# A change to a kernel

A Trainium2 kernel in raw Bass. Each change is traced through the code before it is run; then its result is given, and at the end why.

## The inputs

From the reference program:

~~~python
D_MODEL = 1024
BATCH = 1
SEQ = 512
DEPTH = 2
DEC_BATCH = 1
DEC_SEQ = 32
PAST_LEN = 128
CHUNK = 64
N_EVEN = (DEPTH + 1) // 2
N_ODD = DEPTH // 2
EPS = 1e-6
NEG_INF = -1e30
A_WIDTH = D_MODEL // 2
A_CONV = 3
B_HEADS = 8
B_KV_HEADS = 2
B_HEAD_DIM = 64
IDX_HEADS = 8
IDX_DIM = 32
TOPK_MAX = 256
Q_BLOCK = 128
REL_BUCKETS = 32
REL_MAX_DIST = 128
RNN_WIDTH = D_MODEL
RNN_BLOCKS = 8
RNN_BLOCK = RNN_WIDTH // RNN_BLOCKS
C_CONV = 4
RG_C = 8.0
MEM_LEN = 256
X_HEADS = 4
X_HEAD_DIM = D_MODEL // X_HEADS
D_FF = 2816
F_CONV = 3
EVEN_SIZES = (A_WIDTH, A_WIDTH, A_WIDTH, B_HEADS * B_HEAD_DIM, B_KV_HEADS * B_HEAD_DIM,
              B_KV_HEADS * B_HEAD_DIM, IDX_HEADS * IDX_DIM, IDX_DIM, IDX_HEADS)
EVEN_IN = 3 * A_WIDTH + B_HEADS * B_HEAD_DIM + 2 * B_KV_HEADS * B_HEAD_DIM + IDX_HEADS * IDX_DIM + IDX_DIM + IDX_HEADS
EVEN_OUT = A_WIDTH + B_HEADS * B_HEAD_DIM
kernel_name = "hybrid_streaming_conv_dsa_rglru_step"
~~~

The reference program's inputs, by name, type and shape:

~~~text
x_prompt: float32 [1, 512, 1024]
x_sample: float32 [1, 32, 1024]
cache_b_k: float32 [1, 1, 128, 2, 64]
cache_b_v: float32 [1, 1, 128, 2, 64]
cache_b_kidx: float32 [1, 1, 128, 32]
state_a_conv: float32 [1, 1, 2, 512]
state_c_conv: float32 [1, 1, 3, 1024]
state_c_h: float32 [1, 1, 1024]
state_ffn_conv: float32 [2, 1, 2, 2816]
cache_mem_k: float32 [2, 1, 256, 4, 256]
cache_mem_v: float32 [2, 1, 256, 4, 256]
mem_prompt: float32 [1, 256, 1024]
rel_table: float32 [32, 8]
g_mix: float32 [2, 1024]
w_in_even: float32 [1, 1024, 2600]
a_conv_w: float32 [1, 3, 512]
b_q_norm: float32 [1, 64]
b_k_norm: float32 [1, 64]
w_out_even: float32 [1, 1024, 1024]
w_in_odd: float32 [1, 1024, 2048]
c_conv_w: float32 [1, 4, 1024]
c_conv_b: float32 [1, 1024]
c_w_a: float32 [1, 8, 128, 128]
c_b_a: float32 [1, 1024]
c_w_i: float32 [1, 8, 128, 128]
c_b_i: float32 [1, 1024]
c_lambda: float32 [1, 1024]
w_out_odd: float32 [1, 1024, 1024]
g_mem: float32 [2, 1024]
g_x: float32 [2, 1024]
w_xq: float32 [2, 1024, 1024]
w_xk: float32 [2, 1024, 1024]
w_xv: float32 [2, 1024, 1024]
x_q_norm: float32 [2, 256]
x_k_norm: float32 [2, 256]
w_xo: float32 [2, 1024, 1024]
g_ffn: float32 [2, 1024]
w_up: float32 [2, 1024, 5632]
f_conv_w: float32 [2, 3, 2816]
f_conv_b: float32 [2, 2816]
w_down: float32 [2, 2816, 1024]
~~~

## The kernel

This version passes the check below. Parts that the changes do not touch are left out, as marked.

~~~python
import math
from contextlib import ExitStack
import numpy as np
import concourse.bass as bass
# ... lines 5 to 13 stand in the diff
HEADS, HD, IDX_HEADS, IDX_DIM = 8, 64, 8, 32
XHEADS, MEM = 4, 256
FF_T, HALF_T = 22, 11
KEYS = PROMPT + PAST + SAMPLE
# ... lines 18 to 36 left out
A_TILES = 4
EVEN_HEAD = 9
# ... lines 39 to 50 left out
C0, T0, COLS = {}, {}, []
_c = _t = 0
for _name, _n, _cols in PHASES:
    C0[_name], T0[_name] = _c, _t
# ... lines 55 to 57 left out
N_CHUNKS, N_EVICTS = _c, _t
# ... lines 59 to 64 left out
QTILES = [(128 * j, 128, 0, 128 * (j + 1), 0 if j == 0 else 16) for j in range(4)] + [(SS, SAMPLE, PROMPT, PAST + SAMPLE, 5)]
# ... lines 66 to 83 left out
        self.base, self.local = 0, 0
# ... lines 85 to 89 left out
        self.base, self.local = self.saved + i * per_turn, 0
    def leave(self, turns):
        assert self.local == self.per_turn, (self.local, self.per_turn)
        self.base, self.local = self.saved + turns * self.per_turn, 0
def build(nc, a, o, scratch, bands):
    ctx = ExitStack()
    with ctx:
        def at(name, shape, dt, offset):
            return nc.alloc_sbuf_tensor_at(name, shape, dt, offset=offset)
# ... lines 99 to 103 left out
        def pack(start, limit, items):
            out = []
            for name, shape, dt in items:
                out.append(at(name, shape, dt, start))
                start += size(shape, dt)
            assert start <= limit, (items[0][0], start, limit)
            return out
        tile_b = size([P, T], F32)
        X_AT = 16512
        XHL_AT = X_AT + KT * T * 4
        HHL_AT = XHL_AT + 2 * KT * T * 4
        HALF_B = size([P, HALF_T, T], F32)
        W_AT = HHL_AT + 2 * HALF_B
        C_AT = W_AT + 6 * CHUNK_MAX * 4
        END = 229344
        X = at("X", [P, KT, T], F32, X_AT)
        XH, XL = pack(XHL_AT, HHL_AT, [("XH", [P, KT, T], F32R), ("XL", [P, KT, T], F32R)])
        HH, HL = pack(HHL_AT, W_AT, [("HH", [P, HALF_T, T], F32R), ("HL", [P, HALF_T, T], F32R)])
        HTAIL, LTAIL = HHL_AT + KT * T * 4, HHL_AT + HALF_B + KT * T * 4
# ... lines 123 to 130 left out
        M_AT = C_AT + sum(size(s, d) for _, s, d in consts)
        RSTD, PR, CST, CSTB, RM, RMC, SP, NSP, SPT, HB, GQ, FST, AST, CSTATE, HST, STAT = pack(C_AT, M_AT, consts)
        IDENT, ONES_D, ONES_X, ONES_B = (CST[:, 128 * i:128 * i + 128] for i in range(4))
        S_AT = M_AT + 4 * 8192
        MK, MV, CK, CV = pack(M_AT, S_AT, [("MK", [P, 8, MEM], F32), ("MV", [P, 2, D], F32), ("CK", [P, 8, MEM], F32),
                                           ("CV", [P, 2, D], F32)])
        MRAW = at("MRAW", [P, 8, MEM], F32, M_AT)
        SQ, SQA, STD = pack(S_AT, END, [("SQ", [P, 2, T], F32), ("SQA", [P, T], F32), ("STD", [P, T], F32)])
        S2 = S_AT + size([P, 2, T], F32) + 2 * tile_b
        IQ, KI, WQ = pack(M_AT + 8192, M_AT + 2 * 8192, [("IQ", [P, 2, T], F32), ("KI", [P, KEYS], F32), ("WQ", [P, 5, 8], F32)])
        QT, KTT, VF, VT, SC, MB, M8 = pack(S2, END, [
            ("QT", [P, 4, T], F32), ("KTT", [P, KEYS], F32), ("VF", [P, T], F32), ("VT", [P, 6, P], F32),
            ("SC", [P, 1312], F32), ("MB", [P, 1440], BF16), ("M8", [P, 8], F32)])
        EB = at("EB", [P, 8, 512], F32, M_AT + 2 * 8192)
# ... lines 145 to 152 stand in the diff
        MH = [at("MH0", [P, 8, MEM], F32R, HHL_AT + A_TILES * T * 4), at("MH1", [P, 8, MEM], F32R, M_AT + 2 * 8192)]
        ML = [at("ML0", [P, 8, MEM], F32R, HHL_AT + HALF_B + A_TILES * T * 4), at("ML1", [P, 8, MEM], F32R, M_AT + 3 * 8192)]
# ... lines 155 to 166 stand in the diff
        PS = nc.alloc_psum_tensor("PS", [P, 2, 2, 512], F32)
        AX = nc.alloc_psum_tensor("AX", [P, 4, 512], F32)
        PSB = PS[:].rearrange("p s h n -> p (s h) n")
        def score_bank(s, h):
            return PS[:, s % 2, h, :] if s else AX[:, 2 + h, :]
        def sem(name):
            return ctx.enter_context(nc.semaphore(name))
        raw_landed = [sem("raw_landed0"), sem("raw_landed1")]
        hi_done, lo_done, chunk_done, evicted = sem("hi_done"), sem("lo_done"), sem("chunk_done"), sem("evicted")
        par_landed, cst_landed, bias_in_landed = sem("par_landed"), sem("cst_landed"), sem("bias_in_landed")
# ... lines 177 to 183 stand in the diff
        msq_ready, msum_ready, mssq_mm, mstd_ready = sem("msq_ready"), sem("msum_ready"), sem("mssq_mm"), sem("mstd_ready")
        rmt_done, rmc_ready, mh_ready, ml_ready = sem("rmt_done"), sem("rmc_ready"), sem("mh_ready"), sem("ml_ready")
        band_mm, band_vec, ki_ready, wt_done, wq_ready = sem("band_mm"), sem("band_vec"), sem("ki_ready"), sem("wt_done"), sem("wq_ready")
        vt_mm, vt_ready, idx_mm, relu_done, idx_sum = sem("vt_mm"), sem("vt_ready"), sem("idx_mm"), sem("relu_done"), sem("idx_sum")
        r2_ready, yc_tap = sem("r2_ready"), sem("yc_tap")
        mb_ready, yc_ready, yh_even, yl_even = sem("mb_ready"), sem("yc_ready"), sem("yh_even"), sem("yl_even")
        qk_done, lg_ready, exp_done, p_ready = sem("qk_done"), sem("lg_ready"), sem("exp_done"), sem("p_ready")
        pt_done, pt_read, pv_done = sem("pt_done"), sem("pt_read"), sem("pv_done")
        xs_done, xnm, xexp, xp, xt_done = sem("xs_done"), sem("xnm"), sem("xexp"), sem("xp"), sem("xt_done")
        xt_read, xpv_done, xyh, xyl = sem("xt_read"), sem("xpv_done"), sem("xyh"), sem("xyl")
        gb_ready, gconv0, gconv, gelu_done = sem("gb_ready"), sem("gconv0"), sem("gconv"), sem("gelu_done")
        hh_ready, hl_ready = sem("hh_ready"), sem("hl_ready")
        lam_a, lam_v, rconv0, rx_ready = sem("lam_a"), sem("lam_v"), sem("rconv0"), sem("rx_ready")
        rxh, rxl, gates_read = sem("rxh"), sem("rxl"), sem("gates_read")
        ig_used, decay_ready, root_ready, scanned, last_kept = sem("ig_used"), sem("decay_ready"), sem("root_ready"), sem("scanned"), sem("last_kept")
        gelu2, ry, ryh, ryl = sem("gelu2"), sem("ry"), sem("ryh"), sem("ryl")
        k1_sq, k1_sum, k1_mm, k1_std, k1_out = sem("k1_sq"), sem("k1_sum"), sem("k1_mm"), sem("k1_std"), sem("k1_out")
        def par(name, i=0, n=1):
            if isinstance(i, int):
                return PR[:, PAR[name][0] + i:PAR[name][0] + i + n]
            return PR[:, bass.ds(i + PAR[name][0], n)]
        def logits(u):
            return LG[u % 6 // 3][:, u % 3, :]
        def halves(ap):
            return ap.rearrange("p (h n) -> p h n", h=2)
# ... lines 209 to 213 left out
        def _(sp):
# ... lines 215 to 264 left out
            for l in range(DEPTH):
# ... lines 266 to 274 left out
                sp.wait_ge(*((yl_even, A_TILES + 5) if l == 0 else (chunk_done, C0["out_odd"])))
# ... lines 276 to 279 left out
                sp.wait_ge(evicted, T0[f"mv{l}"] + 2)
# ... lines 281 to 290 left out
                sp.wait_ge(gb_ready, FF_T * (l + 1))
                n += store(o["f_state"][l], FST[:])
                sp.wait_ge(out_stored, 16 * n)
            for m in range(KT):
                sp.wait_ge(evicted, T0["down1b"] + m + 1)
# ... lines 296 to 298 left out
        def _(pool):
            def lo(c, cols, parity, halved=False):
                cuts = parts(None, cols, halved)
                for n, first, last in cuts:
# ... lines 303 to 318 stand in the diff
                    n += 1
                if n == 0:
# ... lines 321 to 329 left out
        def _(act):
            def hi(c, parity, cols, turn):
                act.wait_ge(raw_landed[parity], turn * 16 + 16)
                if not isinstance(c, int) or c >= 2:
                    act.wait_ge(chunk_done, c - 1)
                cuts = parts(c if isinstance(c, int) else None, cols)
                for _, first, last in cuts:
                    act.activation(WHI[parity][:, first:last], WRAW[parity][:, first:last],
                                   ACT.Copy).then_inc(hi_done, 2 // len(cuts))
# ... lines 339 to 341 left out
            def norm_tile(norm, m, k):
# ... lines 343 to 345 left out
                act.activation(XH[:, m, :], X[:, m, :], ACT.Copy, scale=par(g, m + g0)).then_inc(xh_ready, 1)
                act.activation(SQ[:, k, :], X[:, m, :], ACT.Square).then_inc(sq_ready, 1)
# ... lines 348 to 355 left out
            def head_square(u, src, ready):
                act.wait_ge(evicted, ready)
                if u:
                    act.wait_ge(hn_mm, u)
                dst = SQ[:, 0, :] if u < 5 else SQ[:, :, 0:MEM] if src.shape[-1] == MEM else SQ[:]
                act.activation(dst, src, ACT.Square).then_inc(hn_sq, 1)
# ... lines 362 to 395 left out
            act.activation(MSQ[:], MRAW[:], ACT.Square).then_inc(msq_ready, 1)
# ... lines 397 to 402 left out
            act.activation(STD[:, 0:MEM], AX[:, 2, 0:MEM], ACT.Sqrt, bias=par("eps")).then_inc(mstd_ready, 1)
# ... lines 404 to 406 left out
            act.wait_ge(evicted, t0 + 3)
# ... lines 408 to 410 left out
            act.activation(KI[96:128, PROMPT + PAST:KEYS], KWB[0:32, SS:T], ACT.Copy).then_inc(ki_ready, 1)
# ... lines 412 to 419 left out
                    act.wait_ge(idx_sum, 4 * s)
                act.activation(RL[0:nq, :, 0:nk], AX[0:nq, :, 0:nk], ACT.Relu).then_inc(relu_done, 1)
# ... lines 422 to 437 stand in the diff
                i = c0 + EVEN_HEAD + 5 * t
                if t == 0:
# ... lines 440 to 477 left out
            def evict_o(j):
                q0, nq = QTILES[j][0:2]
# ... lines 480 to 496 left out
            def cross(l):
# ... lines 498 to 518 left out
                for s in range(1, 7):
                    if s < 5:
                        exponentials(s)
                    if s < 6:
# ... lines 523 to 526 left out
                        if XUNITS[v] < 4:
                            act.activation(PTX[:, v % 2, :, :], AX[:, 0:2, :], ACT.Copy).then_inc(xt_read, 1)
                        else:
                            act.activation(PTX[:, v % 2, 0, 0:256], AX[:, 0, 0:256], ACT.Copy).then_inc(xt_read, 1)
                    if s == 1:
                        head_std(u0 + XHEADS - 1, False)
                    if s >= 2:
                        v, u = s - 2, XUNITS[s - 2]
                        act.wait_ge(xpv_done, b + v + 1)
                        if u < 4:
                            act.activation(HH[:, 2 * u:2 * u + 2, 0:PROMPT], AX[:, 2:4, :], ACT.Copy).then_inc(xyh, 1)
                        else:
                            act.activation(HH[:, 0:8, SS:T], AX[:, 2, 0:256].rearrange("p (m q) -> p m q", q=SAMPLE),
                                           ACT.Copy).then_inc(xyh, 1)
            def ffn_up(l, half):
                ph = f"up{l}{half}"
                c0, t0, f0 = C0[ph], T0[ph], HALF_T * "ab".index(half)
# ... lines 544 to 550 stand in the diff
                    between()
                    act.wait_ge(evicted, f * 2 + (t0 + 2))
                    act.activation(HH[:, f, :], H32[:], ACT.Copy).then_inc(hh_ready, 1)
                ahead(c0)
                if half == "a":
                    std(READS[ph])
# ... lines 557 to 562 left out
            def softplus():
                act.activation(SP[:], par("lam", 0, 8), ACT.Abs).then_inc(lam_a, 1)
                act.wait_ge(lam_a, 1)
                act.activation(SP[:], SP[:], ACT.Exp, scale=-1.0).then_inc(lam_a, 1)
            def odd_layer():
# ... lines 568 to 577 stand in the diff
                def gate_tanh(m):
                    act.wait_ge(chunk_done, c0 + [GATES_BEHIND.get(item) for item in ODD].index(m) + 1)
                    act.activation(halves(RA[m]), AX[:, 0:2, 0:H], ACT.Tanh, scale=0.5,
# ... lines 581 to 583 left out
                    act.activation(halves(RIG), AX[:, 2:4, 0:H], ACT.Tanh, scale=0.5,
                                   bias=HB[:, 8 + m:9 + m]).then_inc(gates_read, 1)
                def decay(m):
                    act.wait_ge(gates_read, 2 * m + 2)
                    act.activation(RU[:, m, :], RA[m], ACT.Tanh, scale=SP[:, m:m + 1], bias=SP[:, m:m + 1]).then_inc(decay_ready, 1)
                    act.wait_ge(decay_ready, 2 * m + 1)
                    act.activation(RA[m], RA[m], ACT.Exp, scale=NSP[:, m:m + 1], bias=NSP[:, m:m + 1]).then_inc(decay_ready, 1)
                def roots(q):
                    act.wait_ge(decay_ready, 8 * q + 8)
                    act.activation(RU[:, 4 * q:4 * q + 4, :], RU[:, 4 * q:4 * q + 4, :], ACT.Sqrt, scale=0.25).then_inc(root_ready, 1)
                def key_square(hd):
# ... lines 595 to 601 stand in the diff
                    act.activation(STD[:, 0:512], odd_key_mean(p), ACT.Sqrt, bias=par("eps")).then_inc(k1_std, 1)
                def gelu(m):
                    act.wait_ge(evicted, t0 + ODD.index(("gate", m)) + 1)
                    act.activation(RG[:, m, :], RG[:, m, :], ACT.Gelu_apprx_tanh).then_inc(gelu2, 1)
                    act.wait_ge(scanned, m + 1)
                    act.activation(HST[:, m, :], RB[:, m, PROMPT - 1:T:T - PROMPT], ACT.Copy).then_inc(last_kept, 1)
                def out_high(m):
                    act.wait_ge(ry, m + 1)
                    act.activation(HH[:, m, :], RB[:, m, :], ACT.Copy).then_inc(ryh, 1)
# ... lines 611 to 664 left out
        def _(pe):
            def product(out, wh, wl, xh, xl, start, stop):
                for w, xs, first, last in ((wh, xh, start, False), (wh, xl, False, False), (wl, xh, False, stop)):
# ... lines 668 to 674 stand in the diff
                    pe.wait_ge(evicted, t - 1)
                for k in range(kt):
                    if halfway is not None and k == kt // 2:
                        halfway()
                    if halved and k == kt // 2:
                        pe.wait_ge(lo_done, c * 2 + 2)
# ... lines 681 to 687 stand in the diff
                if behind is not None:
                    ins = behind()
                ins.then_inc(chunk_done, 1)
# ... lines 691 to 702 stand in the diff
                    pe.wait_ge(hn_std, HN_BEFORE[norm])
                for i in range(2):
                    ins = pe.matmul(AX[:, i, 0:H], ONES_D, SQA[:, i * H:(i + 1) * H], start=True, stop=True)
                ins.then_inc(ssq_done, 1)
            def head_mean(u):
                if u < 5:
                    pe.wait_ge(hn_sq, u + 1)
                    cuts, src, ones = [(0, H), (H, T)], SQ[:, 0, :], ONES_B
                else:
                    pe.wait_ge(hn_sum, u - 4)
                    cuts = [(0, MEM)] if 5 <= u < 9 else [(0, H), (H, T)]
                    src, ones = SQA[:], ONES_X
# ... lines 715 to 718 left out
                for i, (lo_, hi_) in enumerate(cuts):
                    ins = pe.matmul(AX[:, i, 0:hi_ - lo_], ones, src[:, lo_:hi_], start=True, stop=True)
                ins.then_inc(hn_mm, 1)
# ... lines 722 to 728 stand in the diff
                if s == 0:
                    pe.wait_ge(ki_ready, 1)
                    pe.wait_ge(kv_landed, 96)
# ... lines 732 to 744 left out
            pe.matmul(AX[:, 2, 0:MEM], ONES_D, MSQ[:, 0, :], start=True, stop=True).then_inc(mssq_mm, 1)
# ... lines 746 to 772 left out
            for t in range(A_TILES):
                for q in range(5):
                    behind = (lambda: index_group(5 + q)) if t == 0 and q < 3 else None
# ... lines 776 to 819 left out
            for p in range(PAIRS + 3):
                if p < PAIRS:
                    j, _, t = UNITS[2 * p]
                    q0, nq, k0, nk, _ = QTILES[j]
# ... lines 824 to 846 left out
                        ins.then_inc(pt_done, 1)
                if p >= 6 and (p - 6) % 4 == 0:
# ... lines 849 to 855 stand in the diff
                norm = READS[f"xq{l}"]
                b = 5 * l
                def scores(s):
# ... lines 859 to 861 left out
                    if s == 1:
                        pe.wait_ge(evicted, t0 + 8)
# ... lines 864 to 933 left out
            def odd_layer():
                c0, t0, norm = C0["odd"], T0["odd"], READS["odd"]
                def gates(c, g):
                    pe.wait_ge(rxl, g + 1)
                    if g:
                        pe.wait_ge(gates_read, 2 * g)
                    for n in range(2):
                        w = slice(1024 + P * n, 1024 + P * n + P)
                        ins = product([AX[:, 2 * n + i, 0:H] for i in range(2)], WHI[c % 2][:, w], WLO[c % 2][:, w],
                                      [HH[:, g, 0:H], HH[:, g, H:T]], [HL[:, g, 0:H], HL[:, g, H:T]], True, True)
                    return ins
                def key_mean(p):
# ... lines 946 to 948 left out
                    pe.matmul(odd_key_mean(p), ONES_X, SQA[:, 0:512], start=True, stop=True).then_inc(k1_mm, 1)
                for i, (kind, m) in enumerate(ODD):
                    c, t = c0 + i, t0 + i
                    g = GATES_BEHIND.get((kind, m))
                    if kind == "key":
                        chunk(c, c % 2, t, t % 2, KT, MH[1], ML[1], ml_ready if m == 0 else None, 8,
                              behind=None if g is None else lambda: gates(c, g))
# ... lines 956 to 962 stand in the diff
                        key_mean(1)
            for l in range(DEPTH):
                if l == 1:
                    odd_layer()
                    memory_values(1)
                    linear("out_odd", KT, HH, HL, ryl, 0)
# ... lines 969 to 977 left out
        def _(dve):
            steps = Steps()
            def link(ins):
                ins.then_inc(v_step, 1)
                dve.wait_ge(v_step, steps.next())
            def norm_tile(norm, m, k):
                g, g0 = GAIN[norm]
                dve.wait_ge(xh_ready, m + (8 * norm + 1))
                dve.scalar_tensor_tensor(XL[:, m, :], X[:, m, :], par(g, m + g0), XHf[:, m, :], ALU.mult,
                                         ALU.subtract).then_inc(xl_ready, 1)
# ... lines 988 to 990 left out
                dve.tensor_tensor(SQA[:], SQA[:], SQ[:, k, :], ALU.add).then_inc(sq_summed, 1)
            def zero_sum(norm):
# ... lines 993 to 995 left out
                link(dve.memset(SQA[:], 0.0))
            def rstd(norm):
                dve.wait_ge(std_ready, norm + 1)
                dve.reciprocal(RSTD[:], STD[:]).then_inc(std_read, 1)
                dve.wait_ge(std_read, STD_USES.index(("n", norm)) + 1)
# ... lines 1001 to 1006 stand in the diff
                dve.tensor_tensor(SQA[:, 0:cols], SQ[:, 0, 0:cols], SQ[:, 1, 0:cols], ALU.add).then_inc(hn_sum, 1)
            def head_rstd(u, cols):
# ... lines 1009 to 1011 left out
                dve.reciprocal(SQA[:, 0:cols], STD[:, 0:cols]).then_inc(std_read, 1)
                dve.wait_ge(std_read, STD_USES.index(("h", u)) + 1)
            def memory_low(l, m):
                dve.wait_ge(mh_ready, 8 * l + m + 1)
                dve.scalar_tensor_tensor(ML[l][:, m, :], MRAW[:, m, :], par("g_mem", 8 * l + m), MHf[l][:, m, :], ALU.mult,
# ... lines 1017 to 1022 stand in the diff
            for m in range(KT):
                if m % 2 == 0:
# ... lines 1025 to 1027 left out
            link(dve.tensor_tensor(MSQ[:, 0:4, :], MSQ[:, 0:4, :], MSQ[:, 4:8, :], ALU.add))
            link(dve.tensor_tensor(MSQ[:, 0:2, :], MSQ[:, 0:2, :], MSQ[:, 2:4, :], ALU.add))
            dve.tensor_tensor(MSQ[:, 0, :], MSQ[:, 0, :], MSQ[:, 1, :], ALU.add).then_inc(msum_ready, 1)
            c0, t0 = C0["in_even"], T0["in_even"]
            def even(i, dst):
                evict(c0 + i, t0 + i, (t0 + i) % 2, dst)
# ... lines 1034 to 1036 left out
            dve.reciprocal(RM[:], STD[:, 0:MEM]).then_inc(std_read, 1)
# ... lines 1038 to 1061 left out
            def index_sum(s):
# ... lines 1063 to 1066 left out
                for i in range(4):
# ... lines 1068 to 1070 left out
                    else:
                        dve.scalar_tensor_tensor(out, RL[0:nq, i, 0:nk], w, out, ALU.mult, ALU.add).then_inc(idx_sum, 1)
                    dve.wait_ge(idx_sum, 4 * s + i + 1)
# ... lines 1074 to 1080 stand in the diff
                    dve.tensor_scalar(WQ[:, 0:4, :], AX[:, 3, 0:32].rearrange("p (j h) -> p j h", j=4), scale, None, ALU.mult)
                    dve.tensor_scalar(WQ[0:32, 4, :], AX[0:32, 3, 32:40], scale, None, ALU.mult).then_inc(wq_ready, 1)
                    dve.wait_ge(wq_ready, 1)
                index_sum(u)
                head_rstd(u, T)
                if u < 4:
                    dve.scalar_tensor_tensor(QT[:, u, :], QT[:, u, :], GQ[:, 0:1], SQA[:], ALU.mult, ALU.mult).then_inc(hn_out, 1)
# ... lines 1088 to 1093 left out
            def key_tile(l, m):
                dve.wait_ge(chunk_done, MKC[l][m] + 1)
                dve.tensor_tensor(MK[:, m, :], PS[:, MKT[l][m] % 2, 0, 0:MEM], RM[:], ALU.mult).then_inc(evicted, 1)
            def key_head(l, hd):
                head_rstd(HN0[f"mk{l}"] + hd, MEM)
                for d in range(2):
                    ins = dve.scalar_tensor_tensor(MK[:, 2 * hd + d, :], MK[:, 2 * hd + d, :], par("xk", 2 * l + d),
                                                   SQA[:, 0:MEM], ALU.mult, ALU.mult)
                ins.then_inc(hn_out, 1)
            def memory_values(l, ch):
                dve.wait_ge(chunk_done, C0[f"mv{l}"] + 4 * ch + 4)
                for mb in range(2):
                    ins = dve.tensor_scalar(MV[:, mb, 512 * ch:512 * ch + 512], PS[:, (T0[f"mv{l}"] + ch) % 2, mb, :],
# ... lines 1107 to 1116 stand in the diff
                if t == 0:
                    dve.wait_ge(r2_ready, 1)
                dve.wait_ge(chunk_done, c0 + i + 1)
                dve.tensor_tensor(halves(CB[:]), PS[:, (t0 + i) % 2, :, 0:H], halves(R2[:]), ALU.mult).then_inc(evicted, 1)
# ... lines 1121 to 1126 left out
                if t:
                    head_sum(HN0["mk0"] + t - 1, MEM)
                    conv_low(t - 1)
                topk(2 if t == 0 else 3)
# ... lines 1131 to 1151 stand in the diff
                    dve.wait_ge(vt_mm, 1)
                    dve.tensor_copy(VT[:, 0:4, :], AX[:, 3, :].rearrange("p (k d) -> p k d", k=4))
                    dve.tensor_copy(VT[0:32, 5, :], AX[0:32, 2, 0:P]).then_inc(vt_ready, 1)
                if t < A_TILES - 1:
# ... lines 1156 to 1166 left out
            for p in range(PAIRS + 4):
# ... lines 1168 to 1186 left out
                if p >= 7 and (p - 7) % 4 == 0:
                    j = (p - 7) // 4
                    q0, nq = QTILES[j][0:2]
# ... lines 1190 to 1205 left out
            def cross(l):
                c0, t0, u0 = C0[f"xq{l}"], T0[f"xq{l}"], HN0[f"xq{l}"]
                rstd(READS[f"xq{l}"])
                def query_head(hd):
                    head_rstd(u0 + hd, T)
                    for d in range(2):
                        ins = dve.scalar_tensor_tensor(QX[:, 2 * hd + d, :], QX[:, 2 * hd + d, :], par("xq", 2 * l + d),
# ... lines 1213 to 1229 left out
                def low_part(s):
                    u = XUNITS[s]
                    dve.wait_ge(xyh, b + s + 1)
                    if u < 4:
                        dve.tensor_tensor(HL[:, 2 * u:2 * u + 2, 0:PROMPT], AX[:, 2:4, :], HHf[:, 2 * u:2 * u + 2, 0:PROMPT],
                                          ALU.subtract).then_inc(xyl, 1)
                    else:
                        dve.tensor_tensor(HL[:, 0:8, SS:T], AX[:, 2, 0:256].rearrange("p (m q) -> p m q", q=SAMPLE),
                                          HHf[:, 0:8, SS:T], ALU.subtract).then_inc(xyl, 1)
# ... lines 1239 to 1260 left out
            def ffn_up(l, half):
                ph = f"up{l}{half}"
                c0, t0, f0 = C0[ph], T0[ph], HALF_T * "ab".index(half)
# ... lines 1264 to 1286 stand in the diff
            def softplus():
                s, s2, r, neg = (SPT[:, i, :] for i in range(4))
                dve.wait_ge(lam_a, 2)
                link(dve.tensor_scalar(r, SP[:], 2.0, None, ALU.add))
                link(dve.reciprocal(r, r))
                link(dve.tensor_tensor(s, SP[:], r, ALU.mult))
                link(dve.tensor_tensor(s2, s, s, ALU.mult))
                link(dve.tensor_scalar(r, s2, 1.0 / 17, None, ALU.mult))
                for n in (15, 13, 11, 9, 7, 5, 3):
                    link(dve.scalar_tensor_tensor(r, r, 1.0 / n, s2, ALU.add, ALU.mult))
                link(dve.scalar_tensor_tensor(r, r, 1.0, s, ALU.add, ALU.mult))
                link(dve.tensor_scalar(neg, par("lam", 0, 8), -1.0, 0.0, ALU.mult, ALU.max))
                link(dve.scalar_tensor_tensor(r, r, 2.0, neg, ALU.mult, ALU.add))
                dve.tensor_scalar(SP[:], r, 2.0, None, ALU.mult)
                dve.tensor_scalar(NSP[:], r, -4.0, None, ALU.mult).then_inc(lam_v, 1)
# ... lines 1302 to 1324 stand in the diff
                def input_gate(m):
                    dve.wait_ge(gates_read, 2 * m + 2)
                    dve.wait_ge(rxl, m + 1)
                    dve.scalar_tensor_tensor(RB[:, m, :], RIG, 1.0, RB[:, m, :], ALU.add, ALU.mult).then_inc(ig_used, 1)
                    dve.wait_ge(ig_used, m + 1)
                    dve.wait_ge(decay_ready, 2 * m + 2)
                    link(dve.scalar_tensor_tensor(RB[:, m, 1:T], RA[m][:, 1:T], 1.0, RB[:, m, 1:T], ALU.add, ALU.mult))
# ... lines 1332 to 1340 left out
                def gated(m):
# ... lines 1342 to 1344 left out
                    dve.tensor_tensor(RB[:, m, :], RG[:, m, :], RB[:, m, :], ALU.mult).then_inc(ry, 1)
                def out_low(m):
                    dve.wait_ge(ryh, m + 1)
                    dve.tensor_tensor(HL[:, m, :], RB[:, m, :], HHf[:, m, :], ALU.subtract).then_inc(ryl, 1)
                def key_sum(hd):
# ... lines 1350 to 1356 stand in the diff
                    dve.reciprocal(SQA[:, 0:512], STD[:, 0:512]).then_inc(std_read, 1)
                    dve.wait_ge(std_read, STD_USES.index(("k", p)) + 1)
                    for i in range(4):
                        ins = dve.scalar_tensor_tensor(MK[:, 4 * p + i, :], MK[:, 4 * p + i, :], par("xk", 2 + i % 2),
# ... lines 1361 to 1366 stand in the diff
                        if m == 0:
                            rstd(READS["odd"])
# ... lines 1369 to 1413 left out
            for l in range(DEPTH):
# ... lines 1415 to 1420 left out
                if l == 0:
                    softplus()
                    for m in range(KT):
                        c, t = C0["down0a"] + m, T0["down0a"] + m
                        dve.wait_ge(chunk_done, c + 1)
                        dve.tensor_tensor(halves(X[:, m, :]), PS[:, t % 2, :, 0:H], halves(X[:, m, :]), ALU.add).then_inc(evicted, 1)
# ... lines 1427 to 1431 left out
def _feature_major(x, np_):
    return np_.ascontiguousarray(x.T.reshape(-1, P, x.shape[0]).transpose(1, 0, 2))
# ... lines 1434 to 1438 left out
def _constants():
# ... lines 1440 to 1451 left out
    return cst, np.concatenate([ident, mask], 1), onehot
def kernel(**inputs):
# ... lines 1454 to 1456 left out
    f = {k: np.asarray(v) for k, v in inputs.items()}
    cat = np.concatenate
# ... lines 1459 to 1466 stand in the diff
    arrays["cst"], arrays["cstb"], arrays["onehot"] = cst, cstb.astype(ml_dtypes.bfloat16), onehot
    order = [h for t in range(4) for h in (t, 4 + t)]
# ... lines 1469 to 1471 left out
    def taps(w):
        return w.reshape(w.shape[0], -1, P).transpose(2, 1, 0).reshape(P, -1)
# ... lines 1474 to 1480 left out
        "a_w": taps(f["a_conv_w"][0]), "c_w": taps(f["c_conv_w"][0]), "c_b": cols(f["c_conv_b"][0]),
        "ba": cols(f["c_b_a"][0]), "bi": cols(f["c_b_i"][0]), "lam": cols(f["c_lambda"][0]),
        "f_w": cat([taps(w) for w in f["f_conv_w"]], 1), "f_b": cat([cols(b) for b in f["f_conv_b"]], 1),
# ... lines 1484 to 1499 left out
    for l in range(DEPTH):
# ... lines 1501 to 1503 left out
        up = _chunks(f["w_up"][l], KT)
# ... lines 1505 to 1509 left out
    odd = _chunks(f["w_in_odd"][0], KT)
    chunks = {"gate": odd[0:8], "conv": odd[8:16], "key": _chunks(f["w_xk"][1], KT)}
    gates = cat([f["c_w_a"][0], f["c_w_i"][0]], 2)
# ... lines 1513 to 1521 left out
    ins = {k: nc.dram_tensor(f"in_{k}", v.shape, mybir.dt.from_np(v.dtype), kind="ExternalInput").ap()
# ... lines 1523 to 1546 left out
~~~

## The check

Each version is built for the chip and then run in the instruction-level simulator with its race detector on. The run must end, and the outputs must be finite and agree with the reference within bounds. A version can fail by a data race, a semaphore race, a deadlock, NaN or inf, wrong values, a read of memory that it has not written, or a refusal by the build. The simulator fills memory that was never written with NaN and refuses most reads of bytes that still belong to an earlier tile. The race detector takes semaphore waits and drains, with what follows from them, as order. Queue order serves between TensorE's matmuls and transposes, except in the row-tile case below; on another engine it does not order a compute instruction's write after an earlier compute instruction's read, whatever the distance. It also counts as data races, when nothing orders them, two engines on one PSUM bank and 32-partition quadrant, reads included; two matmuls from different row tiles of one tiling mode into one bank and quadrant; and two Pool instructions in which different Q7 cores both read or both write the same 16 partitions, the cores being counted from each operand's start partition. A wait on an engine's compute instruction covers its earlier compute instructions. Most reads of SBUF or PSUM bytes last written under another tensor's name are refused, padding included.

## Change 1, to the kernel above

~~~diff
--- before.py
+++ after.py
@@ -5,9 +5,12 @@
 from concourse import mybir
 P = 128
 PROMPT, GAP, SAMPLE = 512, 4, 32
-SS = PROMPT + GAP
+SS = PROMPT
 T = SS + SAMPLE
 H = T // 2
+GS = PROMPT + GAP
+TG = GS + SAMPLE
+HP = PROMPT // 2
 D, KT = 1024, 8
 PAST = 128
 DEPTH = 2
@@ -145,8 +148,8 @@
         BT, OH, RT, MSQ = pack(M_AT + 2 * 8192, S_AT, [("BT", [8, 640], F32), ("OH", [32, 640], F32),
                                                        ("RT", [32, 8], F32), ("MSQ", [P, 8, MEM], F32)])
         LG = [at("LG0", [P, 3, 512], F32, HTAIL), at("LG1", [P, 3, 512], F32, LTAIL)]
-        UB, CB = pack(HTAIL, HHL_AT + HALF_B, [("UB", [P, 552], F32), ("CB", [P, T], F32)])
-        R2, YC = pack(LTAIL, W_AT, [("R2", [P, T], F32), ("YC", [P, T], F32)])
+        UB, CB = pack(HTAIL, HHL_AT + HALF_B, [("UB", [P, 4 + TG], F32), ("CB", [P, T], F32)])
+        R2, YC = pack(LTAIL, W_AT, [("R2", [P, T], F32), ("YC", [P, TG], F32)])
         RL = at("RL", [P, 4, 512], F32, HHL_AT)
         KWB = at("KWB", [P, T], F32, HTAIL + 2208)
         PTS = at("PTS", [P, 2, 2, 4, 4, P], F32, XHL_AT)
@@ -155,12 +158,13 @@
         QX = at("QX", [P, 8, T], F32, S2)
         PX0, PX1 = at("PX0", [P, 4, MEM], F32, HTAIL), at("PX1", [P, 4, MEM], F32, LTAIL)
         PTX = at("PTX", [P, 2, 2, 512], F32, XHL_AT)
-        GB, YB, GE, H32 = pack(S2, END, [("GB", [P, 552], F32), ("YB", [P, T], F32), ("GE", [P, T], F32),
+        GB, YB, GE, H32 = pack(S2, END, [("GB", [P, 4 + TG], F32), ("YB", [P, TG], F32), ("GE", [P, TG], F32),
                                          ("H32", [P, T], F32)])
-        RB, RCV, *RA = pack(S2, END, [("RB", [P, 8, T], F32), ("RCV", [P, 552], F32)] + [
+        RB, RCV, *RA = pack(S2, END, [("RB", [P, 8, T], F32), ("RCV", [P, 4 + TG], F32)] + [
             (f"RA{m}", [P, T], F32) for m in range(3)])
         RA = [ra[:] for ra in RA] + [at(f"RA{3 + 3 * i}", [P, 3, T], F32, (HTAIL, LTAIL)[i])[:, n, :] for i in range(2) for n in range(3)]
         RIG = RA.pop()
+        TB = at("TB", [P, TG], F32, S_AT + 2 * MEM * 4)
         RU, RG = at("RU", [P, 8, T], F32, HHL_AT), at("RG", [P, 8, T], F32, HHL_AT + HALF_B)
         XHf, HHf, MHf = XH[:].bitcast(F32), HH[:].bitcast(F32), [m[:].bitcast(F32) for m in MH]
         WHIf = [w[:].bitcast(F32) for w in WHI]
@@ -177,7 +181,7 @@
         x_landed = [sem(f"x_landed{i}") for i in range(KT // 2)]
         mem_landed, kv_landed, cache_landed, out_stored = sem("mem_landed"), sem("kv_landed"), sem("cache_landed"), sem("out_stored")
         band_out, band_in = sem("band_out"), sem("band_in")
-        v_step, pool_init = sem("v_step"), sem("pool_init")
+        v_step = sem("v_step")
         xh_ready, xl_ready, sq_ready, sq_summed = sem("xh_ready"), sem("xl_ready"), sem("sq_ready"), sem("sq_summed")
         ssq_done, std_ready, std_read = sem("ssq_done"), sem("std_ready"), sem("std_read")
         hn_sq, hn_sum, hn_mm, hn_std, hn_out = sem("hn_sq"), sem("hn_sum"), sem("hn_mm"), sem("hn_std"), sem("hn_out")
@@ -303,16 +307,10 @@
                     pool.wait_ge(hi_done, c * 2 + n)
                     pool.tensor_tensor(WLO[parity][:, first:last], WRAW[parity][:, first:last], WHIf[parity][:, first:last],
                                        ALU.subtract).then_inc(lo_done, 2 // len(cuts))
-            def unused_columns(first, last):
-                pool.memset(HHf[:, first:last, PROMPT:SS], 0.0).then_inc(pool_init, 1)
-                pool.memset(HL[:].bitcast(F32)[:, first:last, PROMPT:SS], 0.0).then_inc(pool_init, 1)
             c = 0
             while c < N_CHUNKS:
-                if c == C0["out_even"]:
-                    pool.wait_ge(chunk_done, c)
-                    unused_columns(A_TILES, KT)
                 halved = c in IN_HALVES
-                stop = min(x for x in (C0["out_even"], C0["odd"], C0["mv1"], N_CHUNKS) if x > c)
+                stop = min(x for x in (C0["odd"], C0["mv1"], N_CHUNKS) if x > c)
                 pair, n = COLS[c:c + 2], 0
                 while c + 2 * n + 2 <= stop and COLS[c + 2 * n:c + 2 * n + 2] == pair and all(
                         (c + 2 * n + k in IN_HALVES) == halved for k in range(2)):
@@ -422,16 +420,16 @@
             for u in range(5):
                 index_relu(u)
                 ahead(c0 + 4 + u)
-                head_square(u, QT[:, u, :] if u < 4 else YC[:], t0 + 4 + u)
+                head_square(u, QT[:, u, :] if u < 4 else YC[:, 0:T], t0 + 4 + u)
                 head_std(u, False)
             def conv_high(t):
                 act.wait_ge(yc_ready, t + 1)
-                act.activation(HH[:, t, :], YC[:], ACT.Copy).then_inc(yh_even, 1)
+                act.activation(HH[:, t, :], YC[:, 0:T], ACT.Copy).then_inc(yh_even, 1)
             def conv_tap(t):
                 act.wait_ge(evicted, t0 + EVEN_HEAD + 5 * t + 3)
-                act.activation(YC[:], UB[:, 4:552], ACT.Copy, scale=par("a_w", 3 * t + 2)).then_inc(yc_tap, 1)
+                act.activation(YC[:], UB[:, 4:4 + TG], ACT.Copy, scale=par("a_w", 3 * t + 2)).then_inc(yc_tap, 1)
                 act.wait_ge(yc_tap, 2 * t + 1)
-                act.activation(UB[:, SS + 2:SS + 4], par("a_hist", 4 * t, 2), ACT.Copy).then_inc(yc_tap, 1)
+                act.activation(UB[:, GS + 2:GS + 4], par("a_hist", 4 * t, 2), ACT.Copy).then_inc(yc_tap, 1)
             act.wait_ge(std_read, 1)
             act.activation(R2[:], RSTD[:], ACT.Square).then_inc(r2_ready, 1)
             for t in range(A_TILES):
@@ -544,7 +542,7 @@
                 q0 = FF_T * l + f0
                 def tile(f, between):
                     act.wait_ge(gb_ready, f + (q0 + 1))
-                    act.activation(YB[:], GB[:, 4:552], ACT.Identity, scale=par("f_w", f * 3 + (3 * q0 + 2)),
+                    act.activation(YB[:], GB[:, 4:4 + TG], ACT.Identity, scale=par("f_w", f * 3 + (3 * q0 + 2)),
                                    bias=par("f_b", f + q0)).then_inc(gconv0, 1)
                     act.wait_ge(gconv, f + (q0 + 1))
                     act.activation(GE[:], YB[:], ACT.Gelu_apprx_tanh).then_inc(gelu_done, 1)
@@ -568,10 +566,10 @@
                 c0, t0 = C0["odd"], T0["odd"]
                 def first_tap(m):
                     act.wait_ge(evicted, t0 + ODD.index(("conv", m)) + 1)
-                    act.activation(RB[:, m, :], RCV[:, 4:552], ACT.Identity, scale=par("c_w", 4 * m + 3),
+                    act.activation(TB[:], RCV[:, 4:4 + TG], ACT.Identity, scale=par("c_w", 4 * m + 3),
                                    bias=par("c_b", m)).then_inc(rconv0, 1)
                     act.wait_ge(rconv0, 2 * m + 1)
-                    act.activation(RCV[:, SS + 1:SS + 4], par("c_hist", 4 * m, 3), ACT.Copy).then_inc(rconv0, 1)
+                    act.activation(RCV[:, GS + 1:GS + 4], par("c_hist", 4 * m, 3), ACT.Copy).then_inc(rconv0, 1)
                 def conv_high(m):
                     act.wait_ge(rx_ready, m + 1)
                     act.activation(HH[:, m, :], RB[:, m, :], ACT.Copy).then_inc(rxh, 1)
@@ -595,7 +593,8 @@
                     act.wait_ge(evicted, MKT[1][2 * hd + 1] + 1)
                     if hd:
                         act.wait_ge(k1_sum, hd)
-                    act.activation(SQ[:, :, 0:MEM], MK[:, 2 * hd:2 * hd + 2, :], ACT.Square).then_inc(k1_sq, 1)
+                    act.activation(SQ[:, 0, 0:2 * MEM].rearrange("p (d n) -> p d n", d=2), MK[:, 2 * hd:2 * hd + 2, :],
+                                   ACT.Square).then_inc(k1_sq, 1)
                 def key_std(p):
                     act.wait_ge(k1_mm, p + 1)
                     std_free(("k", p))
@@ -668,7 +667,8 @@
                     for dst, x in zip(out, xs):
                         ins = pe.matmul(dst, w, x, start=first, stop=last)
                 return ins
-            def chunk(c, parity, t, slot, kt, rh, rl, ready=None, base=0, skip=0, halfway=None, behind=None):
+            def chunk(c, parity, t, slot, kt, rh, rl, ready=None, base=0, skip=0, halfway=None, behind=None,
+                      first_cut=H):
                 halved = isinstance(c, int) and c in IN_HALVES
                 pe.wait_ge(lo_done, c * 2 + (1 if halved else 2))
                 if not isinstance(t, int) or t >= 2:
@@ -681,7 +681,7 @@
                     if ready is not None:
                         pe.wait_ge(ready, base[k] if isinstance(base, list) else base + k + 1)
                     w = slice(skip + P * k, skip + P * k + P)
-                    cut = [slice(0, H), slice(H, T)] if rh.shape[-1] == T else [slice(0, MEM)]
+                    cut = [slice(0, first_cut), slice(first_cut, T)] if rh.shape[-1] == T else [slice(0, MEM)]
                     ins = product([PS[:, slot, i, 0:c_.stop - c_.start] for i, c_ in enumerate(cut)],
                                   WHI[parity][:, w], WLO[parity][:, w], [rh[:, k, c_] for c_ in cut],
                                   [rl[:, k, c_] for c_ in cut], k == 0, k == kt - 1)
@@ -691,12 +691,14 @@
             def linear(ph, kt, rh, rl, ready, base, behind_first=None, first=0):
                 c0, t0, n = C0[ph], T0[ph], LEN[ph]
                 for m in (0, 1):
-                    chunk(c0 + m, (c0 + m) % 2, t0 + m, (t0 + m) % 2, kt, rh, rl, ready if m == 0 else None, base)
+                    chunk(c0 + m, (c0 + m) % 2, t0 + m, (t0 + m) % 2, kt, rh, rl, ready if m == 0 else None, base,
+                          first_cut=HP if m == 0 and ph[0:2] == "up" else H)
                     if m == 0 and behind_first:
                         behind_first()
                 with pe.Fori(1, n // 2) as i:
                     for k in range(2):
-                        chunk(i * 2 + (c0 + k), (c0 + k) % 2, i * 2 + (t0 + k), (t0 + k) % 2, kt, rh, rl)
+                        chunk(i * 2 + (c0 + k), (c0 + k) % 2, i * 2 + (t0 + k), (t0 + k) % 2, kt, rh, rl,
+                              first_cut=HP if k == 0 and ph[0:2] == "up" else H)
             def mean_square(norm):
                 pe.wait_ge(sq_summed, 8 * norm + 8)
                 if HN_BEFORE[norm]:
@@ -722,7 +724,7 @@
             c0, t0 = C0["in_even"], T0["in_even"]
             def even_chunk(i, halfway=None):
                 chunk(c0 + i, (c0 + i) % 2, t0 + i, (t0 + i) % 2, KT, XH, XL, xl_ready if i == 0 else None, 0,
-                      halfway=halfway)
+                      halfway=halfway, first_cut=HP if i >= EVEN_HEAD and (i - EVEN_HEAD) % 5 == 2 else H)
             def index_group(s):
                 j, half = IDX_GROUPS[s]
                 q0, nq, k0, nk, _ = QTILES[j]
@@ -849,7 +851,6 @@
                     attend((p - 6) // 4)
             c0, t0 = C0["out_even"], T0["out_even"]
             pe.wait_ge(yl_even, A_TILES + 5)
-            pe.wait_ge(pool_init, 2)
             linear("out_even", KT, HH, HL, None, 0)
             def cross(l):
                 c0, t0, u0 = C0[f"xq{l}"], T0[f"xq{l}"], HN0[f"xq{l}"]
@@ -956,7 +957,7 @@
                     else:
                         chunk(c, c % 2, t, t % 2, KT, XH, XL, xl_ready if i == 1 else None, 8 * norm,
                               halfway=(lambda: mean_square(norm)) if i == 1 else None,
-                              behind=None if g is None else lambda: gates(c, g))
+                              behind=None if g is None else lambda: gates(c, g), first_cut=HP if kind == "conv" else H)
                     if (kind, m) == ("conv", 6):
                         key_mean(0)
                     if (kind, m) == ("gate", 2):
@@ -1001,6 +1002,11 @@
             def evict(c, t, slot, dst, wait=True):
                 dve.wait_ge(chunk_done, c + 1)
                 dve.tensor_tensor(halves(dst), PS[:, slot, :, 0:H], halves(RSTD[:]), ALU.mult).then_inc(evicted, 1)
+            def evict_conv(c, slot, dst, factor):
+                dve.wait_ge(chunk_done, c + 1)
+                dve.tensor_tensor(dst[:, GS + 4:GS + 4 + SAMPLE], PS[:, slot, 1, HP:HP + SAMPLE], factor[:, PROMPT:T], ALU.mult)
+                dve.tensor_tensor(halves(dst[:, 4:4 + PROMPT]), PS[:, slot, :, 0:HP], halves(factor[:, 0:PROMPT]),
+                                  ALU.mult).then_inc(evicted, 1)
             def head_sum(u, cols):
                 dve.wait_ge(hn_sq, u + 1)
                 dve.wait_ge(hn_out, u)
@@ -1017,6 +1023,7 @@
                                          ALU.subtract).then_inc(ml_ready, 1)
             zero_sum(0)
             dve.memset(UB[:, 0:4], 0.0)
+            dve.memset(UB[:, GS:GS + 2], 0.0)
             dve.wait_ge(par_landed, 16)
             dve.tensor_scalar(HB[:], par("ba", 0, 16), 0.5, None, ALU.mult)
             dve.tensor_scalar(GQ[:], par("bq"), float(HD) ** -0.5, None, ALU.mult)
@@ -1074,7 +1081,7 @@
                 if half and j < 4:
                     link(dve.memset(SC[0:64, SC_OFF[j] + nk - 64:SC_OFF[j] + nk], NEG))
             for u in range(5):
-                even(4 + u, QT[:, u + 1, :] if u < 3 else (YC[:], VF[:])[u - 3])
+                even(4 + u, QT[:, u + 1, :] if u < 3 else (YC[:, 0:T], VF[:])[u - 3])
                 if u == 0:
                     dve.wait_ge(wt_done, 1)
                     scale = float(IDX_HEADS * IDX_DIM) ** -0.5
@@ -1107,10 +1114,10 @@
                                             RMC[:, mb:mb + 1], None, ALU.mult)
                 ins.then_inc(evicted, 1)
             def last_columns(ap):
-                return ap.rearrange("p (s n) -> p s n", s=2)[:, :, 34:36]
+                return ap.rearrange("p (s n) -> p s n", s=2)[:, :, SAMPLE - 2:SAMPLE]
             def conv_low(t):
                 dve.wait_ge(yh_even, t + 1)
-                dve.tensor_tensor(HL[:, t, :], YC[:], HHf[:, t, :], ALU.subtract).then_inc(yl_even, 1)
+                dve.tensor_tensor(HL[:, t, :], YC[:, 0:T], HHf[:, t, :], ALU.subtract).then_inc(yl_even, 1)
                 dve.wait_ge(yl_even, t + 1)
             for t in range(A_TILES):
                 i = EVEN_HEAD + 5 * t
@@ -1131,21 +1138,22 @@
                 dve.wait_ge(chunk_done, c0 + i + 3)
                 dve.wait_ge(evicted, t0 + i + 2)
                 slot = (t0 + i + 2) % 2
-                dve.tensor_tensor(AST[:, t, :].rearrange("p (s n) -> p s n", s=2), last_columns(PS[:, slot, 1, H - 72:H]),
-                                  last_columns(CB[:, T - 72:T]), ALU.mult)
-                dve.tensor_tensor(halves(UB[:, 4:552]), PS[:, slot, :, 0:H], halves(CB[:]), ALU.mult).then_inc(evicted, 1)
+                dve.tensor_tensor(AST[:, t, :].rearrange("p (s n) -> p s n", s=2), last_columns(PS[:, slot, 1, HP - SAMPLE:HP + SAMPLE]),
+                                  last_columns(CB[:, T - 2 * SAMPLE:T]), ALU.mult)
+                evict_conv(c0 + i + 2, slot, UB, CB)
                 if t == 0:
                     index_sum(7)
                 else:
                     topk(1)
                 dve.wait_ge(yc_tap, 2 * t + 2)
-                link(dve.scalar_tensor_tensor(YC[:], UB[:, 3:551], par("a_w", 3 * t + 1), YC[:], ALU.mult, ALU.add))
-                link(dve.scalar_tensor_tensor(YC[:], UB[:, 2:550], par("a_w", 3 * t), YC[:], ALU.mult, ALU.add))
+                link(dve.scalar_tensor_tensor(YC[:], UB[:, 3:3 + TG], par("a_w", 3 * t + 1), YC[:], ALU.mult, ALU.add))
+                link(dve.scalar_tensor_tensor(YC[:], UB[:, 2:2 + TG], par("a_w", 3 * t), YC[:], ALU.mult, ALU.add))
                 key_tile(0, 2 * t + 1)
                 topk(3)
                 even(i + 4, CB[:])
                 dve.wait_ge(evicted, t0 + i + 5)
-                dve.tensor_tensor(YC[:], CB[:], YC[:], ALU.mult).then_inc(yc_ready, 1)
+                dve.tensor_tensor(YC[:, 0:PROMPT], CB[:, 0:PROMPT], YC[:, 0:PROMPT], ALU.mult)
+                dve.tensor_tensor(YC[:, PROMPT:T], CB[:, PROMPT:T], YC[:, GS:TG], ALU.mult).then_inc(yc_ready, 1)
                 if t:
                     key_head(0, t - 1)
                 if t == 0:
@@ -1264,23 +1272,24 @@
                 q0 = FF_T * l + f0
                 if half == "a":
                     link(dve.memset(GB[:, 0:4], 0.0))
+                    link(dve.memset(GB[:, GS + 4 - GAP:GS + 4], 0.0))
                     rstd(READS[ph])
                 with dve.Fori(0, HALF_T) as f:
                     steps.enter(f, 2)
-                    dve.wait_ge(chunk_done, f * 2 + (c0 + 1))
-                    dve.tensor_tensor(halves(GB[:, 4:552]), PS[:, t0 % 2, :, 0:H], halves(RSTD[:]), ALU.mult).then_inc(evicted, 1)
+                    evict_conv(f * 2 + c0, t0 % 2, GB, RSTD)
                     dve.wait_ge(evicted, f * 2 + (t0 + 1))
                     dve.tensor_copy(FST[:, f + f0, 0:2], GB[:, 2 + PROMPT:4 + PROMPT])
-                    dve.tensor_copy(FST[:, f + f0, 2:4], GB[:, 550:552])
-                    dve.tensor_copy(GB[:, SS + 2:SS + 4], par("f_hist", f * 4 + 4 * q0, 2)).then_inc(gb_ready, 1)
+                    dve.tensor_copy(FST[:, f + f0, 2:4], GB[:, 2 + TG:4 + TG])
+                    dve.tensor_copy(GB[:, GS + 2:GS + 4], par("f_hist", f * 4 + 4 * q0, 2)).then_inc(gb_ready, 1)
                     dve.wait_ge(gconv0, f + (q0 + 1))
-                    link(dve.scalar_tensor_tensor(YB[:], GB[:, 3:551], par("f_w", f * 3 + (3 * q0 + 1)), YB[:], ALU.mult, ALU.add))
-                    dve.scalar_tensor_tensor(YB[:], GB[:, 2:550], par("f_w", f * 3 + 3 * q0), YB[:], ALU.mult,
+                    link(dve.scalar_tensor_tensor(YB[:], GB[:, 3:3 + TG], par("f_w", f * 3 + (3 * q0 + 1)), YB[:], ALU.mult, ALU.add))
+                    dve.scalar_tensor_tensor(YB[:], GB[:, 2:2 + TG], par("f_w", f * 3 + 3 * q0), YB[:], ALU.mult,
                                              ALU.add).then_inc(gconv, 1)
                     dve.wait_ge(gelu_done, f + (q0 + 1))
-                    link(dve.tensor_tensor(GE[:], GE[:], RSTD[:], ALU.mult))
+                    dve.tensor_tensor(H32[:, PROMPT:T], GE[:, GS:TG], RSTD[:, PROMPT:T], ALU.mult)
+                    link(dve.tensor_tensor(H32[:, 0:PROMPT], GE[:, 0:PROMPT], RSTD[:, 0:PROMPT], ALU.mult))
                     dve.wait_ge(chunk_done, f * 2 + (c0 + 2))
-                    dve.tensor_tensor(halves(H32[:]), PS[:, (t0 + 1) % 2, :, 0:H], halves(GE[:]), ALU.mult).then_inc(evicted, 1)
+                    dve.tensor_tensor(halves(H32[:]), PS[:, (t0 + 1) % 2, :, 0:H], halves(H32[:]), ALU.mult).then_inc(evicted, 1)
                     dve.wait_ge(hh_ready, f + (q0 + 1))
                     dve.tensor_tensor(HL[:, f, :], H32[:], HHf[:, f, :], ALU.subtract).then_inc(hl_ready, 1)
                 steps.leave(HALF_T)
@@ -1302,23 +1311,25 @@
             def odd_layer():
                 c0, t0 = C0["odd"], T0["odd"]
                 def last_columns(ap):
-                    return ap.rearrange("p (s n) -> p s n", s=2)[:, :, 33:36]
+                    return ap.rearrange("p (s n) -> p s n", s=2)[:, :, SAMPLE - 3:SAMPLE]
                 def conv_in(i, m):
                     t = t0 + i
                     if m:
                         dve.wait_ge(rx_ready, m)
                     dve.wait_ge(chunk_done, c0 + i + 1)
-                    dve.tensor_tensor(CSTATE[:, m, :].rearrange("p (s n) -> p s n", s=2), last_columns(PS[:, t % 2, 1, H - 72:H]),
-                                      last_columns(RSTD[:, T - 72:T]), ALU.mult)
-                    evict(c0 + i, t, t % 2, RCV[:, 4:552])
+                    dve.tensor_tensor(CSTATE[:, m, :].rearrange("p (s n) -> p s n", s=2), last_columns(PS[:, t % 2, 1, HP - SAMPLE:HP + SAMPLE]),
+                                      last_columns(RSTD[:, T - 2 * SAMPLE:T]), ALU.mult)
+                    evict_conv(c0 + i, t % 2, RCV, RSTD)
                 def taps(m):
                     dve.wait_ge(evicted, t0 + ODD.index(("conv", m)) + 1)
                     dve.wait_ge(rconv0, 2 * m + 2)
                     for n in (2, 1):
-                        link(dve.scalar_tensor_tensor(RB[:, m, :], RCV[:, 1 + n:549 + n], par("c_w", 4 * m + n), RB[:, m, :],
+                        link(dve.scalar_tensor_tensor(TB[:], RCV[:, 1 + n:1 + n + TG], par("c_w", 4 * m + n), TB[:],
                                                       ALU.mult, ALU.add))
-                    dve.scalar_tensor_tensor(RB[:, m, :], RCV[:, 1:549], par("c_w", 4 * m), RB[:, m, :], ALU.mult,
-                                             ALU.add).then_inc(rx_ready, 1)
+                    dve.scalar_tensor_tensor(RB[:, m, 0:PROMPT], RCV[:, 1:1 + PROMPT], par("c_w", 4 * m), TB[:, 0:PROMPT],
+                                             ALU.mult, ALU.add)
+                    dve.scalar_tensor_tensor(RB[:, m, PROMPT:T], RCV[:, 1 + GS:1 + TG], par("c_w", 4 * m), TB[:, GS:TG],
+                                             ALU.mult, ALU.add).then_inc(rx_ready, 1)
                 def conv_low(m):
                     dve.wait_ge(rxh, m + 1)
                     dve.tensor_tensor(HL[:, m, :], RB[:, m, :], HHf[:, m, :], ALU.subtract).then_inc(rxl, 1)
@@ -1350,7 +1361,7 @@
                     dve.wait_ge(k1_sq, hd + 1)
                     if hd >= 2:
                         dve.wait_ge(k1_out, 1)
-                    dve.tensor_tensor(SQA[:, MEM * (hd % 2):MEM * (hd % 2) + MEM], SQ[:, 0, 0:MEM], SQ[:, 1, 0:MEM],
+                    dve.tensor_tensor(SQA[:, MEM * (hd % 2):MEM * (hd % 2) + MEM], SQ[:, 0, 0:MEM], SQ[:, 0, MEM:2 * MEM],
                                       ALU.add).then_inc(k1_sum, 1)
                 def key_heads(p):
                     dve.wait_ge(k1_std, p + 1)
@@ -1361,6 +1372,7 @@
                                                        SQA[:, MEM * (i // 2):MEM * (i // 2) + MEM], ALU.mult, ALU.mult)
                     ins.then_inc(k1_out, 1)
                 link(dve.memset(RCV[:, 0:4], 0.0))
+                link(dve.memset(RCV[:, GS + 4 - GAP:GS + 4], 0.0))
                 for i, (kind, m) in enumerate(ODD):
                     if kind == "key":
                         key_tile(1, m)
@@ -1459,8 +1471,7 @@
     zeros = np.zeros
     arrays = {}
     def tokens(prompt, sample):
-        gap = zeros((GAP, prompt.shape[1]), np.float32)
-        return _feature_major(cat([prompt, gap, sample], 0), np)
+        return _feature_major(cat([prompt, sample], 0), np)
     arrays["x"] = tokens(f["x_prompt"][0], f["x_sample"][0])
     arrays["mem"] = _feature_major(f["mem_prompt"][0], np)
     cst, cstb, onehot = _constants()
~~~

### Trace

1. Hunks in order.
 - Constants: SS 516→512, T 548→544, H 274→272; new GS=516, TG=548, HP=256.
 - Buffers: UB, GB and RCV stay 552 wide; YC, YB and GE become TG wide; new TB sits at S_AT+2048.
 - Pool: `pool_init`, `unused_columns` and the stop at `C0["out_even"]` are removed.
 - ACT: YC is sliced to 0:T, the taps read `4:4+TG`, and history goes to GS+1 or GS+2 up to GS+4. First taps of the odd layer go to TB, and key squares to `SQ[:, 0, 0:512]`.
 - PE: `first_cut` gives conv chunks the cuts 0:256 and 256:544; the `pool_init` wait is dropped.
 - DVE: new `evict_conv`, new memsets in UB, GB and RCV, compaction of YC, H32 and RB, and new `last_columns`.
 - Host: the gap rows leave the tokens.

2. Space. X is 8·544·4 = 17408 B, so XHL_AT = 33920, HHL_AT = 68736, HALF_B = 23936 and W_AT = 116608. HTAIL = 86144, and the tail to 92672 is 6528 B. UB+CB is 2208+2176 = 4384. R2+YC is 2176+2192 = 4368. RA3 as [P,3,544] is 6528, an exact fit. LG0 is 6144. MH0 ends at 77440+8192 = 85632, below HTAIL. PTS needs 32768 of 34816. The S2 pack of the odd layer shrinks from 26368 to 26144 and S2 itself moves down. No assertion is threatened.

3. PSUM cuts. A conv chunk writes PS[slot,0,0:256] and PS[slot,1,0:288]; both fit a 512-column bank. `evict_conv` reads columns 256:288 of bank 1 for the sample and `0:HP` of both for the prompt. For `last_columns`, 224:288 splits into two runs of 32: the last two are prompt 510, 511 and sample 30, 31, and CB[480:544] matches. Plain chunks keep 272+272. Phases "upXY" use HP for the even member only, matching GB; the second member is evicted by H.

4. Removed Pool memsets. Who now fills HH/HL tiles 4..7? QTILES cover 0:512 by four tiles and 512:544 by the fifth, so no unwritten gap column is left. PE still has `pe.wait_ge(yl_even, A_TILES + 5)`. The removed waits were Pool on `chunk_done, c` for its own memsets and PE on `pool_init, 2`. The grouping loop no longer has a stop at `C0["out_even"]`. Part of that loop is left out, but `lo` still takes chunks in order and waits on `hi_done`.

5. TB against SQ. TB occupies bytes 2048..4240 of SQ's 4352. Key squares write bytes 0..2048 and `key_sum` reads `SQ[:, 0, 0:MEM]` and `SQ[:, 0, MEM:2 * MEM]`, all under SQ's name. Does ACT overwrite TB while DVE reads it? `first_tap(1)` waits for evicted of conv 1. That increment follows `dve.wait_ge(rx_ready, m)` with m=1, which follows the last TB read. The norm's reads of SQ precede RSTD, which the first conv eviction uses, so the first TB write is ordered too. This holds for m=7 likewise.

6. `ffn_up`. At f=0, `evict_conv` waits chunk_done c0+1 and increments evicted to t0+1, which the next line awaits and which covers the sample write as well. H32 is now written before the second eviction. Could it hit the previous turn's `HL = H32 - HHf` read? The wait on evicted at f·2+t0+1 is on a later DVE instruction and covers that read. ACT's H32 read is covered by `hh_ready`. The `link` on the prompt product covers the sample product before the in-place eviction. GB's earlier tap reads are closed through `gconv` → `gelu_done`.

7. Gap bytes of GB and RCV. Prompt lands in 4:516 and sample in 520:552, leaving 516:520. The memsets `GB[:, GS + 4 - GAP:GS + 4]` and the same for RCV cover 516:520, all four columns. The first taps over 4:552 therefore read only written bytes. History then replaces 518:520 in GB (before the tap) and 517:520 in RCV (after it).

8. Gap bytes of UB. The line is `dve.memset(UB[:, GS:GS + 2], 0.0)`, that is 516:518. Who writes 518:520 before the first read? At t=0 the former eviction wrote `UB[:, 4:552]` whole. Now `evict_conv(c0 + i + 2, slot, UB, CB)` writes 520:552 and 4:516 only. ACT then waits evicted at t0+9+3 and runs `act.activation(YC[:], UB[:, 4:4 + TG], ...)`, reading 4:552. The history copy `UB[:, GS + 2:GS + 4]` = 518:520 comes next, behind `act.wait_ge(yc_tap, 2 * t + 1)`, which needs that very read to finish. So for t=0 the history cannot precede the read. At t=1..3 the columns hold the previous tile's history, and only the first trip is exposed.

9. Could another tenant have written those bytes? They lie at HTAIL+2072..2080. KWB starts at HTAIL+2208, RL ends at 68736+8192 = 76928, MH0 ends at 85632, and LG0 and PX0 come later in the kernel. No printed line writes them under UB or any other name before tile 0. The left-out lines are unchanged code, in which the full-width eviction supplied these columns.

10. What the two elements do: they make YC[514:516] undefined. The DVE taps keep those positions, then `YC[:, PROMPT:T]` is overwritten from `YC[:, GS:TG]` (516:548), so 514 and 515 are replaced by sample products. The compacted result is finite and correct: sample 0 uses UB 518:520 only in the later DVE taps, after history. The harm is the read itself, not wrong outputs.

11. Remaining places. The compaction writes YC 512:544 while reading 516:548. The read runs ahead of the write, and the Trainium skill's VectorE page gives `tensor_tensor` no 2-port mode, so the halves are not processed at once. HST takes columns 511 and 543 with step 32, the right ends. The sections of the scan that are left out cannot be judged.

12. Weighing. Orders, space and PSUM cuts close. The one fault is certain on every schedule: the first `conv_tap` reads UB[:, 518:520], never written. The forecast is a failure by a read of unwritten memory at tile 0; the same event could be reported as NaN on the way.

Verdict before the run: it reads memory that it has not written, or goes out of bounds (chance of passing: 6 in 100).

### Result

The version read memory that it had not written, or went out of bounds.

~~~text
RuntimeError: Attempt to read data for sbuf tensor UB_101 (id: 58) accessed memory that's partially uninitialized
~~~

## Trying a fix

Step 8 found this fault: the message's `UB_101` is `UB`, and the partially uninitialized columns are 518:520, which `dve.memset(UB[:, GS:GS + 2], 0.0)` leaves out. A repair must fill them before tile 0's `conv_tap`. Widening that memset does so once; the `GB` and `RCV` memsets already cover all four columns.

~~~diff
--- before.py
+++ after.py
@@ -1024,5 +1024,5 @@
             zero_sum(0)
             dve.memset(UB[:, 0:4], 0.0)
-            dve.memset(UB[:, GS:GS + 2], 0.0)
+            dve.memset(UB[:, GS:GS + 4], 0.0)
             dve.wait_ge(par_landed, 16)
             dve.tensor_scalar(HB[:], par("ba", 0, 16), 0.5, None, ALU.mult)
~~~

With 0:4 and 516:520 set and `evict_conv` filling 4:516 and 520:552, the first read of 4:552 meets only written columns. The memset is earlier on the DVE than the eviction that `conv_tap` awaits, so that wait covers it, and the history copy comes after the read. No count or space changes. The remaining risk is a second fault in later phases, above all in left-out scan lines that use the boundary between prompt and sample. Chance of passing: 83 in 100.

The patched version passed the check.

The run confirms the widened `UB` memset under the check; the patched version was not run on a chip. Filling the columns is not the only possible repair, as the try's "must" suggests: a first tap split to skip 518:520 would not read them either. The widened memset cures the fault by giving the first read defined bytes, adds no wait, and keeps the compact token layout, giving up no part of the change. The pass also answers the forecast's worry about left-out scan lines as far as the check goes. Since every hunk ran together, none is proven alone.

## Why change 1 failed

The deciding rule is the checker's: most reads of memory never written are refused, even where the value is later discarded. Before the change, tile 0's full-width eviction covered the gap along with the prompt and sample, so no memset was needed there. The message does not name the reader; the first `conv_tap` is the likely one.

By the code a chip would not be harmed (not run): the stray values reach only YC columns 514 and 515, which `YC[:, PROMPT:T]` overwrites before `yc_ready`, and the sample taps that need the history run after `yc_tap`.

The trace in hindsight. Step 8 decided it, with the column count and the order of read and history copy both right. Step 9 found no printed earlier writer, and the failing run bears out that no left-out line filled all of the missing columns first. Step 10 rightly traced the values to YC columns that are discarded. The patched version's pass shows no second failure under the check in the spaces, PSUM cuts, TB sharing and removed `pool_init` waits of steps 2 to 6.

To carry over. When one full-width write is split around a gap, add up the columns that each remaining write covers and compare them with the first trip's full read, counting history copies only if they come before that read.
